# Two-layer trunk with retention, pooling, attention, gated feed-forward and scaled layer norms

A Trainium2 kernel in raw Bass, and a series of changes to it. Each change is traced through the code, then its result is given.

The sync engine streams weight tiles into the six-slot ring `raw`; the scalar engine rounds each into `w_hi`, the vector engine puts the remainder in `w_lo`, and the tensor engine multiplies both parts into the PSUM tensor `ps`. Each projection is added to `xres` divided by `ALPHA`, and four layer norms (`m` = 0 to 3) follow the two mixers and the two feed-forward blocks. For each norm, `load_params` brings gain and bias into `lnp`, `scale_gain` multiplies the gain by `ALPHA`, and `inverse_root` with `ln_root` makes `rstd` as 1/sqrt(`ALPHA ** 2` times variance plus `EPS`). `norm_quarter` normalises `xres` in quarters, which are turned through PSUM into `T` for the next matmuls. Every engine runs its own instruction stream, with counting semaphores such as `var_ready`, `std_ready`, `gain_ready`, `lnp_landed`, `ln_chunk` and `turned` ordering them.

## The inputs

The reference program's inputs, by name, type and shape:

~~~text
x: float32 [1, 256, 2048]
ln_gain: float32 [2, 2, 2048]
ln_bias: float32 [2, 2, 2048]
even_w_in: float32 [1, 2048, 5120]
pool_w: float32 [1, 4, 256, 256]
pool_scale: float32 [1, 1024]
even_w_out: float32 [1, 2048, 2048]
attn_w_qkv: float32 [1, 2048, 2560]
attn_b_qkv: float32 [1, 2560]
attn_sinks: float32 [1, 32]
attn_w_out: float32 [1, 2048, 2048]
ffn_w_in: float32 [2, 2048, 11264]
ffn_conv_w: float32 [2, 3, 11264]
ffn_conv_b: float32 [2, 11264]
ffn_w_out: float32 [2, 5632, 2048]
~~~

## The kernel

This version passes the check below. Parts that the changes do not touch are left out, as marked.

~~~python
from contextlib import ExitStack
import numpy as np
import concourse.bass as bass
from concourse import mybir
F32 = mybir.dt.float32
F32R = mybir.dt.float32r
ALU = mybir.AluOpType
ACT = mybir.ActivationFunctionType
AX_X = mybir.AxisListType.X
P = 128
SEQ, D = 256, 2048
TOK = SEQ // P
KT = D // P
COLS = 512
GK = 4
KG = KT // GK
NCH = D // COLS
D_FF = 5632
FC = D_FF // COLS
FT = 2 * D_FF // P
TPC = COLS // P
CONV = 3
ALPHA = 4 ** 0.25
EPS = 1e-5
RH, RD = 4, 256
RW = RH * RD
WINDOWS = (2, 4, 8, 16)
AH, AD, KVH = 32, 64, 4
PAIRS = AH // 2
MASKED = -1e37
CONSTS = 16 * 14
ARENA = 14080
RING = 6
HI_LEAD, LO_LEAD = 4, 3
EVEN_COLS = [0, 512, 1024, 1536, 2048, 2560, 4096, 4608, 3072, 3584]
EVEN_OUT_KG = [2, 3, 0, 1]
ODD_COLS = [2048, 0, 512, 1024, 1536]
ODD_OUT_ORDER = [(0, 0), (0, 1), (1, 0), (1, 1), (0, 2), (1, 2), (2, 0), (0, 3), (1, 3), (2, 1), (2, 2), (2, 3)] + \
                [(3, kg) for kg in range(KG)]
ODD_OUT_BANKS = [0, 2, 6, 0]
ODD_OUT_ENDS = {8: 0, 9: 1, 12: 2}
S_EVEN_IN = 0
S_EVEN_OUT = S_EVEN_IN + len(EVEN_COLS) * KG
S_FFN0 = S_EVEN_OUT + NCH * KG
FFN_GROUPS = 3 * KG * FC
S_ODD_IN = S_FFN0 + FFN_GROUPS
S_ODD_OUT = S_ODD_IN + len(ODD_COLS) * KG
S_FFN1 = S_ODD_OUT + NCH * KG
S_END = S_FFN1 + FFN_GROUPS
S_FFN = [S_FFN0, S_FFN1]
FILL_X, FILL_RET, FILL_LN0, FILL_LN1, FILL_ATT, FILL_LN2 = 0, 8, 12, 20, 28, 36
FILL_LN = [FILL_LN0, FILL_LN1, FILL_LN2]
ATT_FILL_BANKS = [2, 3, 2, 3, 4, 5, 4, 5]
ATT_FILL_AT = {0: 0, 1: 2, 4: 4, 6: 6}
ENDS = 3
LN_UNITS = [(0, 0), (0, 1), (1, 0), (1, 1), (0, 2), (1, 2), (0, 3), (1, 3)]
END_TURNS = {6: 0, 9: 1}
HALVES_BY = [1, 4, 5, 8]
def fill_bank(n):
    if FILL_ATT <= n < FILL_LN2:
        return ATT_FILL_BANKS[n - FILL_ATT]
    return 4 + n % 4
TP_EVEN = 0
TP_FFN0 = TP_EVEN + 8
TP_ODD = TP_FFN0 + 4 * FC
TP_FFN1 = TP_ODD + 1 + KT // 2
TP_FFN = [TP_FFN0, TP_FFN1]
RET_AT = 24
PARAMS_AT = 19
POOL_AT = 32
ATT_AT = S_ODD_IN + 2 * KG
BURSTS = PAIRS + 2
TURNS = FC - 2
LOOP_OWN = 12
class Count:
    def __init__(self):
        self.n, self.turn, self.per, self.start = 0, None, 0, 0
    def now(self):
        return self.n if self.turn is None else self.n + self.turn * self.per
    def enter(self, turn, per):
        self.turn, self.per, self.start = turn, per, self.n
    def leave(self, turns):
        assert self.n - self.start == self.per, (self.n - self.start, self.per)
        self.n, self.turn = self.start + self.per * turns, None
def build_trunk(nc, x, ln_gain, ln_bias, even_w_in, pool_w, pool_scale, even_w_out, attn_w_qkv, attn_b_qkv,
                attn_sinks, attn_w_out, ffn_w_in, ffn_conv_w, ffn_conv_b, ffn_w_out,
# ... lines 87 to 94 left out
    with ExitStack() as ctx:
        sb = lambda name, shape, dt=F32: ctx.enter_context(nc.sbuf_tensor(name, shape, dt))
        sem = lambda name: ctx.enter_context(nc.semaphore(name))
        xres = sb("xres", [P, TOK, D])
        T = sb("T", [P, KT, 2 * SEQ], F32R)
        with nc.sbuf_tensor("w_lo", [P, RING, GK, COLS], F32R) as w_lo:
            pass
        raw = sb("raw", [P, RING, GK, COLS])
        w_hi = sb("w_hi", [P, RING, GK, COLS], F32R)
        with nc.sbuf_tensor("pw", [P, 4, 2, 256], F32) as pw:
            pass
        gT = sb("gT", [P, TPC, 2 * SEQ], F32R)
        ident = sb("ident", [P, P])
        taps = sb("taps", [P, 8, FT])
        qk_bias = sb("qk_bias", [P, 18])
        p_scale = sb("p_scale", [P, 8])
        stats = sb("stats", [P, TOK, NCH, 6])
        mean_var = sb("mean_var", [P, TOK, 2])
        rstd = sb("rstd", [P, TOK])
        shift = sb("shift", [P, 1])
        ln_eps = sb("ln_eps", [P, 1])
        arena = sb("arena", [P, ARENA])
        used_words = [0]
        def take(*shape):
            n = int(np.prod(shape))
            a = arena[:, used_words[0]:used_words[0] + n]
            used_words[0] += n
            assert used_words[0] <= ARENA, used_words[0]
            names = "abcd"[:len(shape)]
            if len(shape) > 1:
                a = a.rearrange(f"p ({' '.join(names)}) -> p {' '.join(names)}",
                                **{c: s for c, s in zip(names, shape)})
            return a
# ... lines 128 to 140 left out
        silu_g = v_nat
        r_stats = sb("r_stats", [P, TOK * RH, 6])
        r_mv = sb("r_mv", [P, TOK * RH, 2])
        r_std = sb("r_std", [P, TOK * RH, 1])
        used_words[0] = 0
        aqT = take(KT, SEQ)
# ... lines 147 to 149 left out
        S = take(2, 3 * P)
        PT = take(2, 3 * P)
        dist = take(3 * P)
        v_bias = take(KVH * AD)
        m_pair, nm, es, rs, rinv = (sb(f"att{i}", [P, PAIRS, 2, 2]) for i in range(5))
        neg_sink = sb("neg_sink", [P, AH, 2])
        sink_row = sb("sink_row", [P, AH])
        used_words[0] = 0
        lnp = take(2, D)
        half = sb("half", [P, 2, 2, SEQ])
        h = take(TPC, CONV - 1 + SEQ)
        conv_g = take(TPC, SEQ)
        conv_v = take(TPC, SEQ)
        gated = take(TPC, SEQ)
        cur = sb("cur", [P, 2, 4, TPC])
        ps = ctx.enter_context(nc.psum_tensor("ps", [P, 8, COLS], F32))
        raw_landed = [sem(f"raw_landed{i}") for i in range(RING)]
        x_landed = [sem(f"x_landed{i}") for i in range(NCH)]
        const_landed = sem("const_landed")
        lnp_landed = sem("lnp_landed")
        stored = sem("stored")
        key_copied = sem("key_copied")
# ... lines 172 to 188 left out
        ret_mixed = sem("ret_mixed")
        ret_out = sem("ret_out")
        ret_gated = sem("ret_gated")
        pooled = sem("pooled")
        pooled_out = sem("pooled_out")
        pool_mixed = sem("pool_mixed")
        pool_out = sem("pool_out")
        pool_hi = sem("pool_hi")
        pool_ready = sem("pool_ready")
        proj_added = sem("proj_added")
        var_ready = sem("var_ready")
        std_ready = sem("std_ready")
        gain_ready = sem("gain_ready")
        gate_turned = sem("gate_turned")
        key_turned = sem("key_turned")
        ln_chunk = sem("ln_chunk")
        conv_done = sem("conv_done")
        gelu_out = sem("gelu_out")
        gated_out = sem("gated_out")
        g_hi = sem("g_hi")
        g_ready = sem("g_ready")
        ffn_added = sem("ffn_added")
        akv_ready = sem("akv_ready")
        att_scored = sem("att_scored")
        att_biased = sem("att_biased")
# ... lines 214 to 235 left out
        def _(sp):
            def load(s, source, turn=0):
                if not isinstance(turn, int) or s >= RING:
                    sp.wait_ge(used, s - RING + 1 + turn * 12)
                sp.dma_start(raw[:, s % RING], source).then_inc(raw_landed[s % RING], 16)
            def load_params(m):
                l, which = divmod(m, 2)
                sp.dma_start(lnp[:, 0], ln_gain[l, which:which + 1, :].to_broadcast([P, D])) \
                    .then_inc(lnp_landed, 16)
                sp.dma_start(lnp[:, 1], ln_bias[l, which:which + 1, :].to_broadcast([P, D])) \
                    .then_inc(lnp_landed, 16)
            def cols(c, n=COLS):
                return slice(c, c + n)
            def even_in(s):
                c, kg = divmod(s - S_EVEN_IN, KG)
                load(s, w_even_in[:, GK * kg:GK * kg + GK, cols(EVEN_COLS[c])])
            def hidden(l, s, c, value, turn=0):
                for kg in range(KG):
                    load(s + kg, w_ffn_in[l][:, GK * kg:GK * kg + GK, bass.ds(c * COLS + value * D_FF, COLS)],
                         turn)
            def output(l, s, c, turn=0):
                for n in range(NCH):
                    load(s + n, w_ffn_out[l][:, bass.ds(c * GK, GK), cols(n * COLS)], turn)
# ... lines 259 to 328 left out
                .then_inc(stored, 16)
            for i, (n0, n1) in enumerate(((0, 2), (2, 3), (3, 4))):
                c = slice(COLS * n0, COLS * n1)
                sp.wait_ge(last_second, i + 1)
                sp.dma_start(out_t[:, 1, c], xres[:, 1, c]).then_inc(stored, 16)
            sp.wait_ge(stored, 16 * 5)
        @block.gpsimd
        def _(pool):
            nc.gpsimd.memset(ident[:], 0.0).then_inc(ident_ready, 1)
            pool.wait_ge(ident_ready, 1)
            nc.gpsimd.affine_select(out=ident[:], in_=ident[:], compare_op=ALU.not_equal, fill=1.0, base=0,
                                    pattern=[[-1, P]], channel_multiplier=1).then_inc(ident_ready, 1)
            pool.wait_ge(gain_ready, 4)
            for i, n in enumerate((2, 3)):
                c = slice(COLS * n, COLS * n + COLS)
                pool.wait_ge(last_normed, i + 1)
                nc.gpsimd.tensor_tensor(xres[:, 0, c], xres[:, 0, c], lnp[:, 0, c], ALU.mult).then_inc(pool_step, 1)
                pool.wait_ge(pool_step, i + 1)
                nc.gpsimd.tensor_tensor(xres[:, 0, c], xres[:, 0, c], lnp[:, 1, c], ALU.add).then_inc(last_scaled, 1)
        @block.scalar
        def _(act):
            def high(s, turn=0):
                if s >= S_END:
                    return
                act.wait_ge(raw_landed[s % RING], 16 * (s // RING + 1) + turn * (16 * (12 // RING)))
                if not isinstance(turn, int) or s >= RING:
                    act.wait_ge(used, s - RING + 1 + turn * 12)
                nc.scalar.activation(w_hi[:, s % RING], raw[:, s % RING], ACT.Copy).then_inc(hi_ready, 1)
            def high_first(k):
                if k < GK - 1:
                    act.wait_ge(first_landed[k], 16)
                else:
                    act.wait_ge(raw_landed[0], 16)
                nc.scalar.activation(w_hi[:, 0, k], raw[:, 0, k], ACT.Copy) \
                    .then_inc(first_hi if k < GK - 1 else hi_ready, 1)
            def fill_high(n, j):
                act.wait_ge(turned, n + 1)
                nc.scalar.activation(T[:, 2 * j:2 * j + 2, 0:SEQ],
                                     ps[:, fill_bank(n)].rearrange("p (t n) -> p t n", t=2),
                                     ACT.Copy).then_inc(t_hi, 1)
            def scale_gain(m):
                act.wait_ge(lnp_landed, 32 * (m + 1))
                nc.scalar.activation(lnp[:, 0], lnp[:, 0], ACT.Copy, scale=ALPHA).then_inc(gain_ready, 1)
            def norm_high(m, u):
                n = FILL_LN[m] + u
                a, q = LN_UNITS[u]
                act.wait_ge(turned, n + 1)
                nc.scalar.activation(T[:, GK * q:GK * q + GK, P * a:P * a + P],
                                     ps[:, fill_bank(n)].rearrange("p (t n) -> p t n", t=GK), ACT.Copy) \
                    .then_inc(t_hi, 1)
            def norm_fill(m, s):
                high(s + 2)
                ln_root(m, 0)
                norm_high(m, 0)
                norm_high(m, 1)
                ln_root(m, 1)
                high(s + 3)
                for u in range(2, 6):
                    norm_high(m, u)
                high(s + 4)
                norm_high(m, 6)
                norm_high(m, 7)
            def halves(n, bank, ended, turn=0):
                act.wait_ge(used, ended + turn * 12)
                if not isinstance(turn, int) or n >= 2:
                    act.wait_ge(added, n - 1 + turn * 4)
                nc.scalar.activation(half[:, n % 2], ps[:, bank:bank + 2, SEQ:2 * SEQ], ACT.Copy) \
                    .then_inc(half_out, 1)
            def ln_root(m, a):
                act.wait_ge(var_ready, 2 + TOK * m + a)
                nc.scalar.activation(rstd[:, a:a + 1], mean_var[:, a, 1:2], ACT.Sqrt, bias=ln_eps[:],
                                     scale=ALPHA ** 2).then_inc(std_ready, 1)
            for s in range(KG):
                for j in (2 * s, 2 * s + 1):
                    fill_high(FILL_X + j, j)
                    if s == 0:
                        high_first(2 * j)
                        high_first(2 * j + 1)
                high(s + 1)
            for s in range(1, S_EVEN_OUT):
                c, kg = divmod(s, KG)
                if kg == 0 and 1 <= c <= 4:
                    for q in range(2):
                        halves(2 * (c - 1) + q, 4 * ((c - 1) % 2) + 2 * q, s)
                if kg == 0 and 5 <= c <= 8:
                    act.wait_ge(used, s)
                    to = (v_nat, u_nat)[(c - 5) // 2]
                    lo, b = COLS * ((c - 5) % 2), 2 * ((c - 5) % 2)
                    nc.scalar.activation(to[:, :, lo:lo + COLS], ps[:, b:b + 2], ACT.Copy).then_inc(vug_out, 1)
                if s == 4 * 9:
                    act.wait_ge(used, s)
# ... lines 420 to 422 left out
                if s == PARAMS_AT + 1:
                    act.wait_ge(params_turned, 1)
                    for l in range(2):
                        nc.scalar.activation(taps[:, 4 * l:4 * l + 4],
                                             ps[:, 4 + l, 0:4 * FT].rearrange("p (t n) -> p t n", t=4), ACT.Copy) \
                            .then_inc(params_ready, 1)
                    nc.scalar.activation(qk_bias[:], ps[:, 6, 0:18], ACT.Copy).then_inc(params_ready, 1)
                    nc.scalar.activation(p_scale[:], ps[:, 6, 32:40], ACT.Copy).then_inc(params_ready, 1)
                hd = s - (RET_AT + 2)
                if 0 <= hd < RH:
                    act.wait_ge(ret_mixed, hd + 1)
                    nc.scalar.activation(y_nat[:, :, RD * hd:RD * hd + RD],
                                         ps[:, mix_bank(hd)].rearrange("p (a n) -> p a n", a=TOK), ACT.Copy) \
                        .then_inc(ret_out, 1)
                if s == RET_AT + 6:
                    act.wait_ge(var_ready, 1)
                    nc.scalar.activation(r_std[:], r_std[:], ACT.Sqrt).then_inc(std_ready, 1)
                i = s - (POOL_AT + 1)
                if 0 <= i < 2:
                    act.wait_ge(pooled, i + 1)
                    for n in (2 * i, 2 * i + 1):
                        nc.scalar.activation(pooledT[:, 2 * n:2 * n + 2],
                                             ps[:, 4 + n].rearrange("p (t n) -> p t n", t=2), ACT.Copy) \
                            .then_inc(pooled_out, 1)
                i = s - (POOL_AT + 3)
                if 0 <= i < 2:
                    act.wait_ge(pool_mixed, i + 1)
                    for n in range(4 * i, 4 * i + 4):
                        nc.scalar.activation(poolT[:, n], ps[:, 4 + n // 2, SEQ * (n % 2):SEQ * (n % 2) + SEQ],
                                             ACT.Copy, scale=p_scale[:, n:n + 1]).then_inc(pool_out, 1)
                if s == POOL_AT + 5:
                    act.wait_ge(pool_out, 8)
                    nc.scalar.activation(gT[:, :, 0:SEQ], poolT[:, 0:4], ACT.Copy).then_inc(pool_hi, 1)
            act.wait_ge(used, S_EVEN_OUT)
            act.wait_ge(pool_out, 8)
            nc.scalar.activation(T[:, 12:16, 0:SEQ], poolT[:, 4:8], ACT.Copy).then_inc(pool_hi, 1)
            nc.scalar.activation(silu_g[:, :, COLS:2 * COLS], ps[:, 2:4], ACT.Silu).then_inc(vug_out, 1)
            for n in range(4):
                fill_high(FILL_RET + n, n)
            for s in range(S_EVEN_OUT, S_FFN0 - 2):
                high(s + HI_LEAD)
            scale_gain(0)
            def gelu(n, q, turn=0):
                act.wait_ge(conv_done, n + turn * 2)
                nc.scalar.activation(conv_g[:, 2 * q:2 * q + 2], conv_g[:, 2 * q:2 * q + 2], ACT.Gelu) \
                    .then_inc(gelu_out, 1)
            def gated_high(n, q, turn=0, to=gT):
                act.wait_ge(gated_out, n + turn * 2)
                nc.scalar.activation(to[:, 2 * q:2 * q + 2, 0:SEQ], gated[:, 2 * q:2 * q + 2], ACT.Copy) \
                    .then_inc(g_hi, 1)
            def feed_forward(l):
                base, tp, gp = S_FFN[l], TP_FFN[l], 2 * FC * l
                norm_fill(2 * l, base)
                for j in range(1, 8):
                    if j == 4:
                        act.wait_ge(used, base + 4)
                        act.wait_ge(added, tp)
                        for a in range(TOK):
                            nc.scalar.activation(tokens(tp + a), ps[:, a], ACT.Copy).then_inc(half_out, 1)
                    high(base + j + HI_LEAD)
                    if j == 5:
                        act.wait_ge(gate_turned, l + 1)
                        for q in range(2):
                            nc.scalar.activation(h[:, 2 * q:2 * q + 2, CONV - 1:],
                                                 ps[:, 2 + q].rearrange("p (t n) -> p t n", t=2), ACT.Copy) \
                                .then_inc(added, 1)
                    if j in (6, 7):
                        gelu(gp + j - 5, j - 6)
                with act.Fori(0, TURNS) as turn:
                    s = base + 2 * KG
                    for j in range(12):
                        high(s + j + HI_LEAD, turn)
                        if j == 0:
                            for q in range(2):
                                halves(tp + 2 + q, 4 + 2 * q, s, turn)
                        if j == 4:
                            for q in range(2):
                                halves(tp + 4 + q, 2 * q, s + 4, turn)
                        if j in (1, 2):
                            gated_high(gp + j, j - 1, turn)
                        if j in (5, 6):
                            gelu(gp + 2 + j - 4, j - 5, turn)
                tail, c = base + FFN_GROUPS - 4 * KG, FC - 1
                scale_gain(2 * l + 1)
                for j in range(14):
                    high(tail + j + HI_LEAD)
                    if j in (0, 4, 8):
                        k = j // 4
                        for q in range(2):
                            halves(tp + 4 * c - 2 + 2 * k + q, (4, 0, 4)[k] + 2 * q, tail + j)
                    if j in (1, 2):
                        gated_high(gp + 2 * (c - 1) + j, j - 1)
                    if j in (5, 6):
                        gelu(gp + 2 * c + j - 4, j - 5)
                    if j in (9, 10):
                        gated_high(gp + 2 * c + j - 8, j - 9, to=T)
            feed_forward(0)
            def attention(s):
                b = s - 1 - ATT_AT
                if 0 <= b - 1 < PAIRS:
                    act.wait_ge(att_turned, b)
                    nc.scalar.activation(PT, ps[:, 6:8, 0:3 * P], ACT.Copy).then_inc(att_pt, 1)
                if 0 <= b < PAIRS:
                    act.wait_ge(att_max, b + 1)
                    for a in range(2):
                        for blk, (lo, n) in enumerate(((0, P), (P, 2 * P))):
                            nc.scalar.activation(S[:, a, lo:lo + n], S[:, a, lo:lo + n], ACT.Exp,
                                                 bias=nm[:, b, a, blk:blk + 1],
                                                 accum_out=rs[:, b, a, blk:blk + 1])
                    nc.scalar.activation(es[:, b], es[:, b], ACT.Exp).then_inc(att_exp, 1)
            norm_fill(1, S_ODD_IN)
            for s in range(S_ODD_IN + 1, S_FFN1 - 2):
                if s == S_ODD_IN + KG:
                    act.wait_ge(akv_ready, 1)
                    act.wait_ge(added, TP_ODD)
                    nc.scalar.activation(half[:, TP_ODD % 2], ps[:, 0:2, 0:SEQ], ACT.Copy).then_inc(half_out, 1)
                if s == S_ODD_IN + KG + 2:
                    act.wait_ge(added, TP_ODD + 1)
                    act.dma_start(akT[64:128, 0:KVH:2], akT[0:64, 0:KVH:2]).then_inc(key_copied, 16)
                    act.dma_start(akT[0:64, 1:KVH:2], akT[64:128, 1:KVH:2]).then_inc(key_copied, 16)
                cc = (s - S_ODD_IN) // KG - 2
                if (s - S_ODD_IN) % KG == 0 and 0 <= cc < 4:
                    for q in range(2):
                        halves(TP_ODD + 1 + 2 * cc + q, q_bank(cc) + 2 * q, s)
                if s - S_ODD_OUT in ATT_FILL_AT:
                    for t in (0, 1):
                        j = ATT_FILL_AT[s - S_ODD_OUT] + t
                        fill_high(FILL_ATT + j, j)
                attention(s)
                high(s + HI_LEAD)
            scale_gain(2)
            feed_forward(1)
            ln_root(3, 0)
            act.wait_ge(shift_ready, 1)
            for n in (2, 3):
                c = slice(COLS * n, COLS * n + COLS)
                nc.scalar.activation(xres[:, 0, c], xres[:, 0, c], ACT.Identity, bias=shift[:], scale=rstd[:, 0:1]) \
                    .then_inc(last_normed, 1)
            ln_root(3, 1)
        @block.vector
        def _(dve):
            own = Count()
            vec = nc.vector
            def chain(ins):
                own.n += 1
                ins.then_inc(dve_step, 1)
                dve.wait_ge(dve_step, own.now())
            def low(s, turn=0):
                if s >= S_END:
                    return
                dve.wait_ge(hi_ready, s + 1 + turn * 12)
                vec.tensor_tensor(w_lo[:, s % RING], raw[:, s % RING], w_hi[:, s % RING].bitcast(F32),
                                  ALU.subtract).then_inc(lo_ready, 1)
            def low_first(k):
                if k < GK - 1:
                    dve.wait_ge(first_hi, k + 1)
                else:
                    dve.wait_ge(hi_ready, 1)
                vec.tensor_tensor(w_lo[:, 0, k], raw[:, 0, k], w_hi[:, 0, k].bitcast(F32), ALU.subtract) \
                    .then_inc(first_lo if k < GK - 1 else lo_ready, 1)
            def fill_low(n, j):
                dve.wait_ge(t_hi, n + 1)
                vec.tensor_tensor(T[:, 2 * j:2 * j + 2, SEQ:2 * SEQ],
                                  ps[:, fill_bank(n)].rearrange("p (t n) -> p t n", t=2),
                                  T[:, 2 * j:2 * j + 2, 0:SEQ].bitcast(F32), ALU.subtract).then_inc(t_ready, 1)
            def pair_sum(to, n, bank, turn=0):
                dve.wait_ge(half_out, n + 1 + turn * 4)
                vec.tensor_tensor(to, ps[:, bank:bank + 2, 0:SEQ], half[:, n % 2], ALU.add).then_inc(added, 1)
            def add_mixed(at, bank):
                return vec.scalar_tensor_tensor(at, ps[:, bank], 1.0 / ALPHA, at, ALU.mult, ALU.add)
            def add_chunk(n, bank, count_in, done=None):
                c = slice(COLS * n, COLS * n + COLS)
                add_mixed(xres[:, :, c], slice(bank, bank + 2)).then_inc(count_in, 1)
                if done is not None:
                    dve.wait_ge(count_in, done)
                    for a in range(TOK):
                        vec.bn_stats(stats[:, a, n], xres[:, a, c])
            def add_half(a, n, bank, count_in=None):
                c = slice(COLS * n, COLS * n + COLS)
                ins = add_mixed(xres[:, a, c], bank)
                if count_in is None:
                    chain(ins)
                else:
                    ins.then_inc(count_in[0], 1)
                    dve.wait_ge(*count_in)
                return vec.bn_stats(stats[:, a, n], xres[:, a, c])
            def inverse_root(m, a):
                vec.bn_aggr(mean_var[:, a], stats[:, a]).then_inc(var_ready, 1)
                dve.wait_ge(std_ready, 2 + TOK * m + a)
                chain(vec.reciprocal(rstd[:, a:a + 1], rstd[:, a:a + 1]))
            def normalise(a, cs):
                for c in cs:
                    ins = vec.scalar_tensor_tensor(xres[:, a, c], xres[:, a, c], mean_var[:, a, 0:1], lnp[:, 0, c],
                                                   ALU.subtract, ALU.mult)
                chain(ins)
                return [vec.scalar_tensor_tensor(xres[:, a, c], xres[:, a, c], rstd[:, a:a + 1], lnp[:, 1, c],
                                                 ALU.mult, ALU.add) for c in cs]
            def norm_quarter(u):
                a, q = LN_UNITS[u]
                normalise(a, [slice(COLS * q, COLS * q + COLS)])[0].then_inc(ln_chunk, 1)
            def norm_low(m, u):
                n = FILL_LN[m] + u
                a, q = LN_UNITS[u]
                dve.wait_ge(t_hi, n + 1)
                vec.tensor_tensor(T[:, GK * q:GK * q + GK, SEQ + P * a:SEQ + P * a + P],
                                  ps[:, fill_bank(n)].rearrange("p (t n) -> p t n", t=GK),
                                  T[:, GK * q:GK * q + GK, P * a:P * a + P].bitcast(F32), ALU.subtract) \
                    .then_inc(t_ready, 1)
            def first_half_norm(m):
                inverse_root(m, 0)
                dve.wait_ge(gain_ready, m + 1)
                norm_quarter(0)
                norm_quarter(1)
            def second_half_norm(m, s):
                inverse_root(m, 1)
                norm_quarter(2)
                norm_quarter(3)
                norm_low(m, 2)
                norm_low(m, 3)
                norm_quarter(4)
                norm_quarter(5)
                norm_low(m, 4)
                norm_low(m, 5)
                if m == 1:
                    low(s + 2)
                norm_quarter(6)
                norm_quarter(7)
                norm_low(m, 6)
                norm_low(m, 7)
                low(s + 3)
            def projection_norm(m, bank, count_in, s):
                low(s + 1)
                dve.wait_ge(last_half, HALVES_BY[m])
                chain(add_half(0, NCH - 1, bank))
                first_half_norm(m)
                norm_low(m, 0)
                norm_low(m, 1)
                low(s + 2)
                dve.wait_ge(used, s)
                chain(add_half(1, NCH - 1, bank + 1, count_in))
                second_half_norm(m, s)
            vec.memset(ln_eps[:], EPS)
            for s in range(KG):
                for j in (2 * s, 2 * s + 1):
                    fill_low(FILL_X + j, j)
                    if s == 0:
                        low_first(2 * j)
                        low_first(2 * j + 1)
                low(s + 1)
            for s in range(1, S_EVEN_OUT):
                c, kg = divmod(s, KG)
                if kg == 0 and 1 <= c <= 4:
                    for q in range(2):
                        to = (qT, kT)[(c - 1) // 2]
# ... lines 677 to 688 left out
                if 0 <= hd < RH:
# ... lines 690 to 692 left out
                    if hd == RH - 1:
                        chain(ins)
                        for i in range(TOK * RH):
                            ins = vec.bn_aggr(r_mv[:, i], r_stats[:, i])
                        chain(ins)
                        vec.tensor_scalar(r_std[:], r_mv[:, :, 1:2], EPS, None, ALU.add).then_inc(var_ready, 1)
                if s == RET_AT + 7:
                    dve.wait_ge(std_ready, 1)
                    chain(vec.reciprocal(r_std[:], r_std[:]))
                    for hd in range(RH):
                        for a in range(TOK):
                            i = TOK * hd + a
                            yy = y_nat[:, a, RD * hd:RD * hd + RD]
                            ins = vec.tensor_scalar(yy, yy, r_mv[:, i, 0:1], r_std[:, i], ALU.subtract, ALU.mult)
                    chain(ins)
                if s == 4 * 9:
                    dve.wait_ge(vug_out, 5)
                    vec.tensor_tensor(y_nat[:, :, 0:COLS], y_nat[:, :, 0:COLS], silu_g[:, :, 0:COLS], ALU.mult) \
                        .then_inc(ret_gated, 1)
                    for blk in range(2):
                        vec.tensor_scalar(neg_sink[:, :, blk], sink_row[:], -1.0, None, ALU.mult)
                if s == POOL_AT + 6:
                    dve.wait_ge(pool_hi, 1)
# ... lines 716 to 751 left out
            def feed_forward(l):
# ... lines 753 to 755 left out
                def current(kind, first):
                    chain(vec.tensor_copy(cur[:, kind], taps[:, 4 * l:4 * l + 4, first]))
                def value_pair(q, n, g, turn=0):
                    convolve(1, q, conv_v, cur, 4 + 2 * q, n, turn)
                    dve.wait_ge(gelu_out, g + turn * 2)
                    vec.tensor_tensor(gated[:, 2 * q:2 * q + 2], conv_v[:, 2 * q:2 * q + 2],
                                      conv_g[:, 2 * q:2 * q + 2], ALU.mult).then_inc(gated_out, 1)
                def gated_low(q, g, turn=0, to=gT):
                    dve.wait_ge(g_hi, g + turn * 2)
                    vec.tensor_tensor(to[:, 2 * q:2 * q + 2, SEQ:2 * SEQ], gated[:, 2 * q:2 * q + 2],
                                      to[:, 2 * q:2 * q + 2, 0:SEQ].bitcast(F32), ALU.subtract) \
                        .then_inc(g_ready, 1)
# ... lines 768 to 826 left out
                for n in range(1, NCH):
                    dve.wait_ge(last_half, HALVES_BY[m] - NCH + 1 + n)
                    ins = add_half(0, n, last_bank(n))
                    if n == 1:
                        low(s1 + 1)
                chain(ins)
                def second_half(n):
                    dve.wait_ge(used, s1 - NCH + 1 + n)
                    return add_half(1, n, last_bank(n) + 1, (ffn_added, out0 + 1 + n))
                if l == 0:
                    first_half_norm(m)
                    second_half(1)
                    norm_low(m, 0)
                    second_half(2)
                    norm_low(m, 1)
                    chain(second_half(3))
                    second_half_norm(m, s1)
                else:
                    inverse_root(m, 0)
                    vec.scalar_tensor_tensor(shift[:], mean_var[:, 0, 0:1], -1.0, rstd[:, 0:1],
                                             ALU.mult, ALU.mult).then_inc(shift_ready, 1)
                    dve.wait_ge(gain_ready, m + 1)
                    normalise(0, [slice(COLS * n, COLS * n + COLS) for n in (0, 1)])[-1].then_inc(last_first, 1)
                    second_half(1)
                    second_half(2)
                    chain(second_half(3))
                    inverse_root(m, 1)
                    for q in (0, 2):
                        done = normalise(1, [slice(COLS * n, COLS * n + COLS) for n in (q, q + 1)])
                        if q == 2:
                            done[0].then_inc(last_second, 1)
                        done[1].then_inc(last_second, 1)
            feed_forward(0)
            def attention_max(s):
# ... lines 861 to 864 left out
                for a in range(2):
                    slope = 2.0 ** (-8.0 / AH * (2 * b + a + 1))
                    ins = vec.scalar_tensor_tensor(S[:, a], dist, slope, ps[:, 4 + a, 0:3 * P],
                                                   ALU.mult, ALU.add)
                ins.then_inc(att_biased, 1)
                dve.wait_ge(att_biased, b + 1)
                vec.tensor_reduce(m_pair[:, b, :, 0], S[:, :, 0:P], AX_X, ALU.max)
                chain(vec.tensor_reduce(m_pair[:, b, :, 1], S[:, :, P:3 * P], AX_X, ALU.max))
                chain(vec.scalar_tensor_tensor(nm[:, b], m_pair[:, b], -1.0, neg_sink[:, 2 * b:2 * b + 2],
                                               ALU.mult, ALU.min))
                vec.tensor_tensor(es[:, b], nm[:, b], neg_sink[:, 2 * b:2 * b + 2], ALU.subtract) \
                    .then_inc(att_max, 1)
            def attention_out(s):
                b = s - 1 - ATT_AT
                if 0 <= b - 1 < PAIRS:
                    dve.wait_ge(att_exp, b)
                    chain(vec.tensor_tensor(es[:, b - 1], rs[:, b - 1], es[:, b - 1], ALU.add))
                    chain(vec.reciprocal(rinv[:, b - 1], es[:, b - 1]))
                if 0 <= b - 2 < PAIRS:
                    p = b - 2
# ... lines 885 to 893 left out
            for s in range(S_ODD_IN + 1, S_FFN1 - 2):
                cc = (s - S_ODD_IN) // KG - 2
                if s == S_ODD_IN + KG:
                    dve.wait_ge(used, s)
                    dve.wait_ge(const_landed, CONSTS + 32)
                    for a in range(TOK):
                        ins = vec.tensor_tensor(av[:, a], ps[:, a, SEQ:2 * SEQ], v_bias, ALU.add)
                    ins.then_inc(akv_ready, 1)
                if s == S_ODD_IN + KG + 1:
# ... lines 903 to 937 left out
        def _(pe):
            mm = nc.tensor.matmul
            def ready(s, turn=0):
                pe.wait_ge(lo_ready, s + 1 + turn * 12)
            def turned_mm(s, kg, k, bank, j):
                t = GK * kg + k
                c = slice(P * j, P * j + P)
                mm(ps[:, bank], w_hi[:, s % RING, k, c], T[:, t], start=kg == 0 and k == 0, stop=False)
                return mm(ps[:, bank, 0:SEQ], w_lo[:, s % RING, k, c], T[:, t, 0:SEQ], start=False,
                          stop=kg == KG - 1 and k == GK - 1)
            def turned_tile(s, kg, bank, j):
# ... lines 949 to 954 left out
                return ins
            def plain_tile(s, src, first_tile, bank, a, start, stop, c=slice(0, COLS), only=None):
                n = c.stop - c.start
                for k in range(GK) if only is None else (only,):
# ... lines 959 to 974 left out
            def turn_quarter(q):
                pe.wait_ge(x_landed[q], 16)
                if q >= 2:
                    pe.wait_ge(t_ready, FILL_X + 2 * q - 2)
                for j in (2 * q, 2 * q + 1):
                    turn_pair(FILL_X + j, j, xres)
# ... lines 981 to 1004 left out
            def ends_first(blocks, each):
                for s, src, tile, bank, start, stop in blocks:
                    ready(s)
                    ins = plain_tile(s, src, tile, bank, 0, start, stop)
                    if each or s == blocks[-1][0]:
                        ins.then_inc(last_half, 1)
# ... lines 1011 to 1050 left out
            def turned_step(s, kg, k, tiles=TPC):
                for j in range(tiles):
                    ins = turned_mm(s, kg, k, j, j)
                return ins
# ... lines 1055 to 1130 left out
            def projection(s, n, kg, bank, first, last, in_g=False):
                for a in range(TOK):
                    ins = plain_tile(s, gT if in_g else T, 0 if in_g else GK * kg, bank + a, a, first, last)
                ins.then_inc(used, 1)
# ... lines 1135 to 1156 left out
            def feed_forward(l):
                base, tp, gp, outs = S_FFN[l], TP_FFN[l], 2 * FC * l, NCH * FC * l
                token_halves(base, 2 * l)
                def turn_gate():
                    pe.wait_ge(half_out, tp + 2)
                    for j in range(TPC):
                        for a in range(TOK):
                            ins = nc.tensor.transpose(ps[:, 2 + j // 2, SEQ * (j % 2) + P * a:SEQ * (j % 2) + P * a + P],
                                                      tokens(tp + a)[:, P * j:P * j + P], ident[:])
                    ins.then_inc(gate_turned, 1)
                def hidden(s, bank, turn=0, waits=(), gate=False):
                    for kg in range(KG):
                        if kg == 1 and gate:
                            turn_gate()
                        ready(s + kg, turn)
                        for j in range(TPC):
                            if kg == 0 and waits and j % 2 == 0:
                                pe.wait_ge(*waits[j // 2])
                            ins = turned_tile(s + kg, kg, bank + j, j)
                        ins.then_inc(used, 1)
                def output(s, c4, c2, turn=0, bank=4, freed=3):
                    pe.wait_ge(g_ready, gp + 2 + c2)
                    for n in range(NCH):
                        if n < 2:
                            pe.wait_ge(added, tp + freed + n + c4)
                        else:
                            pe.wait_ge(ffn_added, outs + n - 1 + c4)
                        ready(s + n, turn)
                        b = bank + 2 * (n % 2)
                        for a in range(TOK):
                            ins = plain_tile(s + n, gT, 0, b + a, a, True, True)
                        ins.then_inc(used, 1)
                hidden(base + KG, 4, gate=True)
                with pe.Fori(0, TURNS) as turn:
                    s = base + 2 * KG
                    pe.wait_ge(added, tp + 2 + turn * 4)
                    hidden(s, 0, turn)
                    output(s + KG, turn * 4, turn * 2, turn)
                    hidden(s + 2 * KG, 4, turn, ((ffn_added, outs + 3 + turn * 4), (ffn_added, outs + 4 + turn * 4)))
                tail, c = base + FFN_GROUPS - 4 * KG, FC - 1
                pe.wait_ge(added, tp + 4 * c - 2)
                hidden(tail, 0)
                hidden(tail + KG, 4, 0, ((added, tp + 4 * c - 1), (added, tp + 4 * c)))
                output(tail + 2 * KG, 4 * (c - 1), 2 * (c - 1), bank=0, freed=5)
                s = tail + 3 * KG
                pe.wait_ge(g_ready, gp + 2 + 2 * c)
                pe.wait_ge(added, tp + 4 * c + 3)
                ready(s)
                for a in range(TOK):
                    ins = plain_tile(s, T, 0, last_bank(0) + a, a, True, True)
                ins.then_inc(used, 1)
                pe.wait_ge(added, tp + 4 * c + 4)
                pe.wait_ge(ffn_added, outs + NCH * c)
                ends = [(s + n, T, 0, last_bank(n), True, True) for n in range(1, NCH)]
                ends_first(ends, True)
                ends_second(ends, 1 if l == 0 else None)
            feed_forward(0)
            def turn_keys():
                pe.wait_ge(half_out, TP_ODD + 1)
                for t in range(2):
                    for a in range(TOK):
                        ins = nc.tensor.transpose(ps[:, 2, SEQ * t + P * a:SEQ * t + P * a + P],
                                                  half[:, TP_ODD % 2, a, P * t:P * t + P], ident[:])
                ins.then_inc(key_turned, 1)
            def burst(b):
                values_and_transposes(b)
                scores(b)
# ... lines 1224 to 1258 left out
            def turn_output(j):
                pe.wait_ge(att_out, 2 * j + 2)
                turn_pair(FILL_ATT + j, j, o_nat)
# ... lines 1262 to 1313 left out
_INS = ["x", "ln_gain", "ln_bias", "even_w_in", "pool_w", "pool_scale", "even_w_out", "attn_w_qkv", "attn_b_qkv",
# ... lines 1315 to 1332 left out
def kernel(**inputs):
# ... lines 1334 to 1337 left out
    for name in _INS:
        a = np.ascontiguousarray(inputs[name])
        arrays[name] = a
        args.append(nc.dram_tensor(name, a.shape, mybir.dt.from_np(a.dtype), kind="ExternalInput").ap())
    for name, a in shape_tables().items():
        arrays[name] = a
        args.append(nc.dram_tensor(name, a.shape, F32, kind="ExternalInput").ap())
    args.append(nc.dram_tensor("out", (1, SEQ, D), F32, kind="ExternalOutput").ap())
# ... lines 1346 to 1349 left out
~~~

## The check

Each version is built for the chip and then run in the instruction-level simulator with its race detector on. The run must end, and the outputs must be finite and agree with the reference within bounds. A version can fail by a data race (a PSUM bank conflict among them), a semaphore race, a deadlock, NaN or inf, wrong values, a read of memory that it has not written, or a refusal by the build. The simulator fills memory that was never written with NaN and refuses most reads of bytes that still belong to an earlier tile.

## Change 1, to the kernel above

~~~diff
--- before.py
+++ after.py
@@ -112,7 +112,6 @@
         mean_var = sb("mean_var", [P, TOK, 2])
         rstd = sb("rstd", [P, TOK])
         shift = sb("shift", [P, 1])
-        ln_eps = sb("ln_eps", [P, 1])
         arena = sb("arena", [P, ARENA])
         used_words = [0]
         def take(*shape):
@@ -198,7 +197,6 @@
         proj_added = sem("proj_added")
         var_ready = sem("var_ready")
         std_ready = sem("std_ready")
-        gain_ready = sem("gain_ready")
         gate_turned = sem("gate_turned")
         key_turned = sem("key_turned")
         ln_chunk = sem("ln_chunk")
@@ -338,7 +336,7 @@
             pool.wait_ge(ident_ready, 1)
             nc.gpsimd.affine_select(out=ident[:], in_=ident[:], compare_op=ALU.not_equal, fill=1.0, base=0,
                                     pattern=[[-1, P]], channel_multiplier=1).then_inc(ident_ready, 1)
-            pool.wait_ge(gain_ready, 4)
+            pool.wait_ge(lnp_landed, 32 * 4)
             for i, n in enumerate((2, 3)):
                 c = slice(COLS * n, COLS * n + COLS)
                 pool.wait_ge(last_normed, i + 1)
@@ -366,9 +364,6 @@
                 nc.scalar.activation(T[:, 2 * j:2 * j + 2, 0:SEQ],
                                      ps[:, fill_bank(n)].rearrange("p (t n) -> p t n", t=2),
                                      ACT.Copy).then_inc(t_hi, 1)
-            def scale_gain(m):
-                act.wait_ge(lnp_landed, 32 * (m + 1))
-                nc.scalar.activation(lnp[:, 0], lnp[:, 0], ACT.Copy, scale=ALPHA).then_inc(gain_ready, 1)
             def norm_high(m, u):
                 n = FILL_LN[m] + u
                 a, q = LN_UNITS[u]
@@ -396,8 +391,7 @@
                     .then_inc(half_out, 1)
             def ln_root(m, a):
                 act.wait_ge(var_ready, 2 + TOK * m + a)
-                nc.scalar.activation(rstd[:, a:a + 1], mean_var[:, a, 1:2], ACT.Sqrt, bias=ln_eps[:],
-                                     scale=ALPHA ** 2).then_inc(std_ready, 1)
+                nc.scalar.activation(rstd[:, a:a + 1], rstd[:, a:a + 1], ACT.Sqrt).then_inc(std_ready, 1)
             for s in range(KG):
                 for j in (2 * s, 2 * s + 1):
                     fill_high(FILL_X + j, j)
@@ -461,7 +455,6 @@
                 fill_high(FILL_RET + n, n)
             for s in range(S_EVEN_OUT, S_FFN0 - 2):
                 high(s + HI_LEAD)
-            scale_gain(0)
             def gelu(n, q, turn=0):
                 act.wait_ge(conv_done, n + turn * 2)
                 nc.scalar.activation(conv_g[:, 2 * q:2 * q + 2], conv_g[:, 2 * q:2 * q + 2], ACT.Gelu) \
@@ -503,7 +496,6 @@
                         if j in (5, 6):
                             gelu(gp + 2 + j - 4, j - 5, turn)
                 tail, c = base + FFN_GROUPS - 4 * KG, FC - 1
-                scale_gain(2 * l + 1)
                 for j in range(14):
                     high(tail + j + HI_LEAD)
                     if j in (0, 4, 8):
@@ -550,7 +542,6 @@
                         fill_high(FILL_ATT + j, j)
                 attention(s)
                 high(s + HI_LEAD)
-            scale_gain(2)
             feed_forward(1)
             ln_root(3, 0)
             act.wait_ge(shift_ready, 1)
@@ -607,7 +598,9 @@
                     dve.wait_ge(*count_in)
                 return vec.bn_stats(stats[:, a, n], xres[:, a, c])
             def inverse_root(m, a):
-                vec.bn_aggr(mean_var[:, a], stats[:, a]).then_inc(var_ready, 1)
+                chain(vec.bn_aggr(mean_var[:, a], stats[:, a]))
+                vec.tensor_scalar(rstd[:, a:a + 1], mean_var[:, a, 1:2], EPS / ALPHA ** 2, None, ALU.add) \
+                    .then_inc(var_ready, 1)
                 dve.wait_ge(std_ready, 2 + TOK * m + a)
                 chain(vec.reciprocal(rstd[:, a:a + 1], rstd[:, a:a + 1]))
             def normalise(a, cs):
@@ -630,7 +623,7 @@
                     .then_inc(t_ready, 1)
             def first_half_norm(m):
                 inverse_root(m, 0)
-                dve.wait_ge(gain_ready, m + 1)
+                dve.wait_ge(lnp_landed, 32 * (m + 1))
                 norm_quarter(0)
                 norm_quarter(1)
             def second_half_norm(m, s):
@@ -661,7 +654,6 @@
                 dve.wait_ge(used, s)
                 chain(add_half(1, NCH - 1, bank + 1, count_in))
                 second_half_norm(m, s)
-            vec.memset(ln_eps[:], EPS)
             for s in range(KG):
                 for j in (2 * s, 2 * s + 1):
                     fill_low(FILL_X + j, j)
@@ -845,7 +837,7 @@
                     inverse_root(m, 0)
                     vec.scalar_tensor_tensor(shift[:], mean_var[:, 0, 0:1], -1.0, rstd[:, 0:1],
                                              ALU.mult, ALU.mult).then_inc(shift_ready, 1)
-                    dve.wait_ge(gain_ready, m + 1)
+                    dve.wait_ge(lnp_landed, 32 * (m + 1))
                     normalise(0, [slice(COLS * n, COLS * n + COLS) for n in (0, 1)])[-1].then_inc(last_first, 1)
                     second_half(1)
                     second_half(2)
~~~

The change moves ALPHA out of the gain: `scale_gain`, `ln_eps` and `gain_ready` go, `inverse_root` writes variance plus `EPS / ALPHA ** 2` into `rstd`, and the gain's readers wait on `lnp_landed`. Two things are to be checked: whether `rstd` times the unscaled `lnp[:, 0]` equals the former product, and whether each `lnp_landed` wait orders its reader after the parameter load it needs.

`load_params` copies `ln_gain` into `lnp[:, 0]`, and that row now stays as loaded. With v the variance, `inverse_root` writes v + EPS/ALPHA² into `rstd`, `ln_root` takes the root in place, and `reciprocal` gives 1/sqrt(v + EPS/ALPHA²) = ALPHA/sqrt(ALPHA²·v + EPS). That is the old `rstd` times ALPHA, the factor the old gain held, so the product is equal. `shift` is made from the same `rstd`, and gpsimd multiplies by the unscaled gain what the scalar engine has scaled by that `rstd`. `chain` ends `bn_aggr` before its result is read, `var_ready` rises with the write of `rstd`, and `std_ready` precedes `reciprocal`.

Each `load_params` raises `lnp_landed` by 16 twice, so loads 0 to m total `32 * (m + 1)`, the count `scale_gain(m)` used to wait for. The DMA page of the Trainium skill says that the full increment means the data has landed. `first_half_norm` waits before its first quarter, and the later quarters follow in the same stream. The last norm's readers, on the vector engine and gpsimd, wait for 128, which is all eight transfers. The sync engine's loads are untouched, and every wait on `gain_ready` shown is replaced, so both places hold.

Verdict: it passes the check.

Result: the version passed the check.

## Change 2, to the kernel above

This one passes the check and is taken as given; a later change starts from it.

~~~diff
--- before.py
+++ after.py
@@ -607,7 +607,9 @@
                     dve.wait_ge(*count_in)
                 return vec.bn_stats(stats[:, a, n], xres[:, a, c])
             def inverse_root(m, a):
-                vec.bn_aggr(mean_var[:, a], stats[:, a]).then_inc(var_ready, 1)
+                chain(vec.bn_aggr(mean_var[:, a], stats[:, a]))
+                vec.tensor_scalar(rstd[:, a:a + 1], mean_var[:, a, 1:2], EPS / ALPHA ** 2, None, ALU.add) \
+                    .then_inc(var_ready, 1)
                 dve.wait_ge(std_ready, 2 + TOK * m + a)
                 chain(vec.reciprocal(rstd[:, a:a + 1], rstd[:, a:a + 1]))
             def normalise(a, cs):
~~~

## Change 3, on top of change 2

~~~diff
--- before.py
+++ after.py
@@ -550,7 +550,6 @@
                         fill_high(FILL_ATT + j, j)
                 attention(s)
                 high(s + HI_LEAD)
-            scale_gain(2)
             feed_forward(1)
             ln_root(3, 0)
             act.wait_ge(shift_ready, 1)
~~~

The change removes the call `scale_gain(2)` that the scalar engine makes just before `feed_forward(1)`. Two things are to be checked: whether `lnp[:, 0]` holds the gain times ALPHA when the norm with `m` equal to 2 reads it, and whether `gain_ready` can reach 3 for `first_half_norm(2)` before the scalar engine's `norm_fill` waits on what that norm produces.

Each `load_params` writes a fresh gain into `lnp[:, 0]`, so the factor from an earlier `scale_gain` does not carry over. For `m` = 2 the row would hold the bare gain. In the version it starts from, `ln_root` still overwrites `rstd` with a root scaled by `ALPHA ** 2`, so that norm would lack ALPHA. The reads stand behind `dve.wait_ge(gain_ready, m + 1)`, so what that wait does comes first.

It asks for 3. Before `feed_forward(1)` the scalar engine has run `scale_gain(0)` and `scale_gain(1)`, leaving `gain_ready` at 2. The remaining call, `scale_gain(3)`, comes after the loop of `feed_forward(1)`. There `norm_fill(2, base)` passes `ln_root(2, 0)`, whose `var_ready` count of 6 `inverse_root(2, 0)` supplies. Then `norm_high(2, 0)` waits for `turned` at `FILL_LN2` + 1 = 37. Norms 0 and 1 gave `ln_chunk` 16 increments, and the seventeenth, for the quarter to be turned, belongs to `norm_quarter(0)`, after the parked wait. Past it, `gated_high` would need `gated_out` at 23 from `value_pair`, also behind that wait. Neither engine can move, and the run deadlocks.

Verdict: it deadlocks.

Result: the version deadlocked.

~~~text
DeadlockException: Deadlock detected!
simulate(): machine quiescent with 55 timeline(s) still parked — deadlock:
  core 0 I-1491: parked on SemWait { wait: SyncWait { sync_type: semaphore, id: 123, ant_name: Some("turned"), wait_mode: sem_ge_imm, wait_value: Some(37), wait_reg: None }, receive_overhead_ns: 8 }
  core 0 I-1493: parked on DeviceAcquire { device: Engine { engine: Activation, component: WAIT_STAGE }, role: OTHER, parts: DeviceParts { mask: 65535, mode: 0 } }
  core 0 I-1495: parked on DeviceAcquire { device: Engine { engine: Activation, component: WAIT_STAGE }, role: OTHER, parts: DeviceParts { mask: 65535, mode: 0 } }
  core 0 I-1497: parked on DeviceAcquire { device: Engine { engine: Activation, component: WAIT_STAGE }, role: OTHER, parts: DeviceParts { mask: 65535, mode: 0 } }
[cut]
~~~

## Change 4, to the kernel above

~~~diff
--- before.py
+++ after.py
@@ -630,7 +630,7 @@
                     .then_inc(t_ready, 1)
             def first_half_norm(m):
                 inverse_root(m, 0)
-                dve.wait_ge(gain_ready, m + 1)
+                dve.wait_ge(lnp_landed, 32 * (m + 1))
                 norm_quarter(0)
                 norm_quarter(1)
             def second_half_norm(m, s):
~~~

The change makes `first_half_norm` wait for `lnp_landed` at `32 * (m + 1)` in place of `gain_ready`, while `scale_gain` still rescales `lnp[:, 0]` in place. Two things are to be checked: whether the `std_ready` wait inside `inverse_root` orders `norm_quarter`'s reads of `lnp[:, 0]` after `scale_gain(m)`, and whether the new count covers both loads of norm `m`.

`first_half_norm` first calls `inverse_root(m, 0)`, which waits for `std_ready` at 2 + 2m, the increment of `ln_root(m, 0)`. On the scalar engine, `scale_gain(0)` precedes `feed_forward(0)`, `scale_gain(1)` stands in that block's tail ahead of `norm_fill(1, S_ODD_IN)`, and `scale_gain(2)` precedes `feed_forward(1)`. Each `norm_fill` also issues `high(s + 2)`, an activation over 4 × 512 = 2048 elements per partition, before `ln_root(m, 0)`. The ScalarE page of the Trainium skill puts the overlap of adjacent activations near 93 ns and the cost at 0.833 ns per element, and the skill's PSUM page states that the ScalarE queue is strict FIFO. In that queue `ln_root(m, 0)` comes after `scale_gain(m)`, so its increment of `std_ready` covers that earlier activation too and orders its write before the reads in `norm_quarter`.

`load_params` adds 16 for the gain and 16 for the bias, so 32, 64 and 96 cover both loads of norms 0, 1 and 2. `scale_gain(m)` waits for the same count, so the new wait is already met and cannot block. Norm 3 on the vector engine, and gpsimd, keep their waits for `gain_ready` at 4, and all four calls remain. The gain still carries ALPHA, and both places hold.

Verdict: it passes the check.

Result: the version passed the check.
